# A change to a kernel

A Trainium2 kernel in raw Bass. Each change is traced through the code before it is run; then its result is given, and at the end why.

## The inputs

From the reference program:

~~~python
D_MODEL = 1024
BATCH = 1
SEQ = 1024
DEPTH = 1
ATT_HEADS = 8
HEAD_DIM = 64
D_ATT = ATT_HEADS * HEAD_DIM
Q_BLOCK = 128
ATT_SCALE = HEAD_DIM ** -0.5
FORGET_BIAS_MEAN = 2.0
D_CONV = 256
CONV_WIDTH = 31
POOL_WINDOWS = (2, 4, 8, 16)
N_POOL = len(POOL_WINDOWS)
POOL_GROUP = 64
D_POOL = N_POOL * POOL_GROUP
D_MIX = D_ATT + D_CONV + D_POOL
D_IN = 3 * D_ATT + ATT_HEADS + 2 * D_CONV + D_POOL
D_FF = 2816
FFN_CONV_WIDTH = 3
EPS = 1e-6
NEG = -1e30
DEPTH_2 = 2
CHUNK = 64
N_A_LAYERS = DEPTH_2 // 2
N_B_LAYERS = DEPTH_2 - N_A_LAYERS
RET_HEADS = 8
RET_QK_DIM = D_MODEL // RET_HEADS
RET_V_DIM = 2 * RET_QK_DIM
RET_QK_WIDTH = RET_HEADS * RET_QK_DIM
RET_WIDTH = RET_HEADS * RET_V_DIM
RET_IN_WIDTH = 2 * RET_QK_WIDTH + 2 * RET_WIDTH
DIFF_HEADS = 8
DIFF_HEAD_DIM = D_MODEL // (2 * DIFF_HEADS)
DIFF_V_DIM = 2 * DIFF_HEAD_DIM
DIFF_QK_WIDTH = DIFF_HEADS * 2 * DIFF_HEAD_DIM
DIFF_WIDTH = DIFF_HEADS * DIFF_V_DIM
DIFF_IN_WIDTH = DIFF_QK_WIDTH + DIFF_WIDTH
def setup_inputs(seed=0):
    out = dict(first_inputs(seed))
    for name, value in second_inputs(seed + 1).items():
        if name != "x":
            out[name + "_2"] = value
    return out
def setup_inputs(seed=0):
    import zlib
    import numpy as np
    out = dict(_drawn_inputs(seed))
    spreads = {}
    factors = {'q_norm_g': 7.245,
     'k_norm_g': 6.254,
     'conv_ln_g': 4.063,
     'conv_ln_b': 3.712,
     'post_norm_2': 2.973,
     'kv_norm_2': 3.611,
     'lam_q2_2': 24.224,
     'lam_k2_2': 200.0,
     'sub_norm_b_2': 105.061,
     'lam_k1_2': 3.436}
    for name, (base, spread) in spreads.items():
        noise = np.random.default_rng([zlib.crc32(name.encode()), seed]).standard_normal(out[name].shape)
        drawn = base * np.exp(spread * noise) if base else spread * noise
        out[name] = __import__('jax').numpy.asarray(drawn.astype(out[name].dtype))
    for name, factor in factors.items():
        out[name] = (out[name] * factor).astype(out[name].dtype)
    return out
~~~

## The kernel

This version passes the check below. Parts that the changes do not touch are left out, as marked.

~~~python
from contextlib import ExitStack
import math
import numpy as np
import concourse.bass as bass
from concourse import mybir
from concourse.alu_op_type import AluOpType as ALU
F32 = mybir.dt.float32
F32R = mybir.dt.float32r
BF16 = mybir.dt.bfloat16
ACT = mybir.ActivationFunctionType
AX = mybir.AxisListType.X
P = 128
S = 1024
D = 1024
KT = D // P
NB = S // P
# ... lines 17 to 19 left out
ATT_PAIRS = 4
# ... lines 21 to 23 left out
RET_HEADS = 8
DIFF_HEADS = 8
LAMBDA_INIT = 0.8 - 0.6 * math.exp(-0.3 * 1)
UNIT = 2048
# ... lines 28 to 44 left out
U_MIX = 0
U_ATT = 4
U_WO = U_ATT + 2 * ATT_PAIRS
# ... lines 48 to 50 left out
U_RET = U_FFN + 3 * FF_GROUPS
U_DIFF = U_RET + 4 * RET_HEADS
# ... lines 53 to 55 left out
def build(nc, io, counts, stop=None):
    made = {"pe": {}, "act": {}, "dve": {}}
    with ExitStack() as ctx:
# ... lines 59 to 67 left out
        A = at("A", [P, KT, S], F32, 0)
# ... lines 69 to 74 left out
        WH = [at(f"WH{n}", [P, UNIT], F32R, (112 + 8 * n) * K) for n in range(2)]
        WL = [at(f"WL{n}", [P, UNIT], F32R, (128 + 8 * n) * K) for n in range(2)]
# ... lines 77 to 100 left out
        PB = [ps("PB0", 1024), ps("PB1", 1024)]
        TBB, OBB = ps("TBB", 1024), ps("OBB", 1024)
        TB = [TBB[:, 0:HALF], TBB[:, HALF:1024]]
        OB = [OBB[:, 0:HALF], OBB[:, HALF:1024]]
        def sem(name):
            return ctx.enter_context(nc.semaphore(name))
        pe_done, act_done, dve_done = sem("pe_done"), sem("act_done"), sem("dve_done")
        raw_full = [sem("raw_full0"), sem("raw_full1")]
        hi_full = [sem("hi_full0"), sem("hi_full1")]
        gain_in = sem("gain_in")
        gain_out = sem("gain_out")
        unit_split = sem("unit_split")
        unit_begun = sem("unit_begun")
        loaded = sem("loaded")
        x_in = [sem(f"x_in{n}") for n in range(4)]
        tabs = sem("tabs")
        spilled = sem("spilled")
        reloaded = sem("reloaded")
        x_again = [sem(f"x_again{n}") for n in range(4)]
        stored = sem("stored")
        conv_taps = sem("conv_taps")
        pooled = sem("pooled")
        swapped = sem("swapped")
        swapped_first = [sem(f"swapped_first{n}") for n in range(4)]
        cleared = sem("cleared")
# ... lines 126 to 155 left out
            def mark(self, name):
                assert name not in self.names, name
                self.names[name] = len(self.names) + 1
                return 1
        def at_mark(x, other, name, i=None):
            got = counts.get(other, {}).get(x.phase)
            if got is None:
                return 1
            base, per, names = got
            return base + names[name] if i is None else i * per + (base + names[name])
# ... lines 166 to 186 left out
        def low_part(dve, n, i=None, per=0):
            s = n % 2
            full = 16 * (n // 2 + 1) if i is None else i * (8 * per) + 16 * (n // 2 + 1)
            dve.e.wait_ge(raw_full[s], full)
            dve.e.wait_ge(hi_full[s], full)
            dve.e.tensor_tensor(WL[s][:, :], RAW[:, :], WH[s][:, :].bitcast(F32),
                                ALU.subtract).then_inc(unit_split, 1)
        def dense(pe, out, slot, tile, xh, xl, name, nk=KT, koff=0, kstride=P, toff=1024,
                  woff=0, start=True, stop=True):
            last = None
            for h in range(2):
                for k in range(nk):
                    if pe.tiles_of and h == 0:
                        pe.e.wait_ge(dve_done, tile_ready(pe, k))
                    c = woff + tile * toff + k * kstride
                    last, first = mm3(pe, out[:, h * HALF:(h + 1) * HALF],
                                      WH[slot][:, c:c + P], WL[slot][:, c:c + P],
                                      xh[:, koff + k, h * HALF:(h + 1) * HALF],
                                      xl[:, koff + k, h * HALF:(h + 1) * HALF],
                                      start and k == 0, stop and k == nk - 1)
                    if pe.fresh:
                        first.then_inc(unit_begun, 1)
                        pe.fresh = False
            pe.tiles_of = None
            if name:
                last.then_inc(pe_done, pe.mark(name))
        def dense_unit(pe, outs, slot, xh, xl, names, order=range(KT), each=None, begun=False):
# ... lines 214 to 237 left out
        def halves(pe, out, w, x, name, start=True, stop=True):
            for h in range(2):
                mm = pe.e.matmul(out[:, h * HALF:(h + 1) * HALF], w, x[:, h * HALF:(h + 1) * HALF],
# ... lines 241 to 350 left out
        def post_a_act(act, ph):
            total_act(act, ph, rbn)
            for k in range(KT):
                act.e.wait_ge(dve_done, at_mark(act, "dve", f"add{k}"))
                act.e.activation(HH[:, k, :], A[:, k, :], ACT.Copy).then_inc(act_done, act.mark(f"hi{k}"))
                if k >= 4:
                    act.e.wait_ge(pe_done, done_in("pe", "diff_first", f"new{k - 4}"))
                act.e.activation(sqn[:, k % 4, :], A[:, k, :], ACT.Square).then_inc(
                    act_done, act.mark(f"again{k}"))
                if k % 2:
                    act.e.dma_start(xs_pieces()[k // 2], A[:, k - 1:k + 1, :]).then_inc(spilled, 16)
        def post_dve(dve, ph, gain, xr_of, split):
# ... lines 363 to 368 left out
            for k in range(KT):
                if k >= 2:
                    dve.e.wait_ge(dve_done, at_mark(dve, "dve", f"add{k - 2}"))
# ... lines 372 to 376 left out
                dve.e.tensor_tensor(A[:, k, :], tmn[:, k % 2, :], xr_of(k), ALU.add).then_inc(dve_done, dve.mark(f"add{k}"))
# ... lines 378 to 381 left out
        def post_b_act(act, ph):
            total_act(act, ph, rbn)
            for n in range(4):
                act.e.wait_ge(dve_done, at_mark(act, "dve", f"add{2 * n + 1}"))
                act.e.dma_start(io["out"].rearrange("(k p) s -> p k s", p=P)[:, 2 * n:2 * n + 2, :],
                                A[:, 2 * n:2 * n + 2, :]).then_inc(stored, 16)
# ... lines 388 to 390 left out
        def spill(act):
            act.e.dma_start(io["xs"].rearrange("(k p) s -> p k s", p=P), A[:, :, :]).then_inc(spilled, 16)
        def idle(x, ph):
            x.start(ph)
        def high_tile(act, k):
            act.e.activation(HH[:, k, :], A[:, k, :], ACT.Copy).then_inc(act_done, act.mark(f"hi{k}"))
        def low_tile(dve, k):
            dve.e.wait_ge(act_done, at_mark(dve, "act", f"hi{k}"))
            dve.e.tensor_tensor(HL[:, k, :], A[:, k, :], HH[:, k, :].bitcast(F32),
                                ALU.subtract).then_inc(dve_done, dve.mark(f"lo{k}"))
        def out_pe(pe, ph, u0, after, order):
            pe.start(ph, after)
            dense_unit(pe, PB, u0 % 2, HH, HL, ((None, "d0"), (None, "d1")), order, None, True)
            for m in range(2, KT):
                if m % 2 == 0:
                    slot = unit(pe, u0 + m // 2)
                if m >= 2:
                    pe.e.wait_ge(dve_done, at_mark(pe, "dve", f"y{m - 2}"))
# ... lines 409 to 418 stand in the diff
                act.e.dma_start(XRB[:, 6, :], xs_pieces()[3][:, 0, :]).then_inc(x_again[3], 16)
                act.e.dma_start(xr7[:, :], xs_pieces()[3][:, 1, :]).then_inc(x_again[3], 16)
            for k in range(KT):
                square_act(act, k, lambda k: f"y{k}")
        def out_dve(dve, ph, u0, add, nth=0):
            dve.start(ph)
            if add:
                dve.e.wait_ge(reloaded, 16 * nth)
            low_part(dve, u0 + 1)
            for m in range(KT):
                dve.e.wait_ge(pe_done, at_mark(dve, "pe", f"d{m}"))
                if add or m < 2:
                    ins = dve.e.tensor_tensor(A[:, m, :], A[:, m, :], PB[m % 2][:, :], ALU.add)
                else:
                    ins = dve.e.tensor_copy(A[:, m, :], PB[m % 2][:, :])
                ins.then_inc(dve_done, dve.mark(f"y{m}"))
                if m % 2 == 0 and m and u0 + m // 2 + 1 < NU:
                    low_part(dve, u0 + m // 2 + 1)
                if m >= 2:
                    sum_dve(dve, m - 1)
            sum_dve(dve, KT - 1)
# ... lines 440 to 457 left out
        def mix_pe(pe, ph):
            pe.start(ph, "norm1")
            slot = unit(pe, U_MIX)
            dense_unit(pe, PB, slot, HH, HL, ((None, "p0"), (None, "p1")))
            slot = unit(pe, U_MIX + 1)
            pe.e.wait_ge(act_done, at_mark(pe, "act", "us0"))
            dense(pe, PB[0], slot, 0, HH, HL, "b0")
            pe.e.wait_ge(act_done, at_mark(pe, "act", "us1"))
            dense(pe, PB[1], slot, 1, HH, HL, "b1")
            slot = unit(pe, U_MIX + 2)
# ... lines 468 to 471 left out
            slot = unit(pe, U_MIX + 3)
# ... lines 473 to 479 left out
        def mix_act(act, ph):
            act.start(ph)
            act.e.wait_ge(dve_done, at_mark(act, "dve", "z3"))
            for g in range(4):
                r = 64 * (g % 2)
                act.e.dma_start(pw[r:r + 64, g // 2, r:r + 64], io["pw"][g]).then_inc(pooled, 16)
            for c in range(2):
                act.e.wait_ge(pe_done, at_mark(act, "pe", f"p{c}"))
                act.e.activation(us[:, c, 16:], PB[c][:, :], ACT.Copy).then_inc(act_done, act.mark(f"us{c}"))
# ... lines 489 to 502 left out
        def mix_dve(dve, ph):
# ... lines 504 to 519 left out
            def add(dst, a, b, name, lo=0):
# ... lines 521 to 566 left out
            e.tensor_scalar(ga[:, 0, :], PB[0][0:8, :], p_("bf")[0:8], None, ALU.add).then_inc(dve_done, dve.mark("gate_z"))
# ... lines 568 to 576 left out
            e.tensor_tensor_scan(gb[:, 0, :], gb[:, 1, :], ga[:, 0, :], 0.0, ALU.add, ALU.add).then_inc(dve_done, dve.mark("g_c8"))
# ... lines 578 to 589 left out
        DB, AO = OB[1], OB[0]
# ... lines 591 to 593 left out
        kN = work("kN", [P, S], F32, 12 * K)
        qh = work("qh", [P, S], F32R, 0)
        kh = work("kh", [P, S], F32R, 4 * K)
# ... lines 597 to 614 left out
        xr = work("xr", [P, HALF], F32, 54 * K)
        sqd = work("sqd", [P, P], F32, 56 * K)
        DIFF_PLAN = [[("g", 0, 0, 4)], [("g", 0, 4, 8)], [("g", 1, 0, 8)], [("q", 0, 0, 8)], [("q", 1, 0, 8)],
# ... lines 618 to 623 stand in the diff
        def transposes(pe, dst, src, blocks, name):
            for c, b in enumerate(blocks):
                mm = pe.e.transpose(dst[:, c * P:(c + 1) * P], src(b), c_("ident"))
            mm.then_inc(pe_done, pe.mark(name))
        def project(pe, part, i, u0, ahead, freed, bank=DB, begun=False):
            x, h, k0, k1 = part
            u, tile = WHERE[x]
            n = u0 + u + (0 if x == "g" else 2 * ahead)
            if (x, h, k0) in (("q", 0, 0), ("v", 0, 0)) and not begun:
                unit(pe, n, i, 2)
            if k0 == 0 and freed:
                freed()
            for k in range(k0, k1):
# ... lines 637 to 639 left out
                mm, first = mm3(pe, bank[:, :], WH[n % 2][:, c:c + P], WL[n % 2][:, c:c + P],
# ... lines 641 to 646 left out
            if k1 == KT:
                mm.then_inc(pe_done, pe.mark(f"D{x}{h}"))
# ... lines 649 to 652 left out
        def attend_pe(pe, i, forget, plan, u0, more, fill=None):
# ... lines 654 to 709 left out
            def values(t):
# ... lines 711 to 713 left out
                if forget:
                    for c in range(2):
                        pe.e.wait_ge(dve_done, at_mark(pe, "dve", f"pt{c}_{t}_{g}", i))
                    for b in range(t + 1):
                        for c in range(2):
                            rows = slice(64 * c, 64 * c + 64)
                            mm = pe.e.matmul(AO[rows, 0:P], vt[:, b, rows], (PT0, PT1)[c][:, b, :],
                                             start=b == 0, stop=b == t, skip_group_check=True)
                else:
                    pe.e.wait_ge(dve_done, at_mark(pe, "dve", f"pt0_{t}_{g}", i))
                    for b in range(t + 1):
                        mm = pe.e.matmul(AO[:, 0:P], PT0[:, b, :], vt[:, b, :], start=b == 0, stop=b == t,
# ... lines 726 to 809 left out
        def rope_half_act(act, x, h, i, bank=DB, first=False):
            act.e.wait_ge(pe_done, at_mark(act, "pe", f"D{x}{h}", i))
            act.e.activation(rope_buffers(x, h, i, first)[0], bank[:, :], ACT.Copy).then_inc(act_done, act.mark(f"raw{x}{h}"))
        def rope_half_dve(dve, x, h, i, first=False):
            raw, turned = rope_buffers(x, h, i, first)
            e, cols, dst = dve.e, slice(h * HALF, (h + 1) * HALF), qN if x == "q" else kN
            nth = 64 * (2 * "qk".index(x) + h + 1)
# ... lines 817 to 820 left out
            else:
                e.wait_ge(swapped, i * 256 + nth)
            e.tensor_tensor(turned, turned, sind[:, cols], ALU.mult).then_inc(dve_done, dve.mark(f"{x}{h}s"))
            e.wait_ge(dve_done, at_mark(dve, "dve", f"{x}{h}s", i))
            e.tensor_tensor(dst[:, cols], dst[:, cols], turned, ALU.add).then_inc(dve_done, dve.mark(f"{x}{h}T"))
        def value_half_act(act, h, i, bank=DB):
            act.e.wait_ge(pe_done, at_mark(act, "pe", f"Dv{h}", i))
            act.e.activation(vF[:, h * HALF:(h + 1) * HALF], bank[:, :], ACT.Copy).then_inc(
                act_done, act.mark(f"rawv{h}"))
        def attend_act(act, i, forget, plan, more, block_out=None, early=(), fill=None):
# ... lines 831 to 838 left out
            def root_of(t):
                if forget and more:
# ... lines 841 to 843 left out
            def halves_out(t):
                for x, h in ended(plan, t, "qkvg"):
                    if x == "g" or not more:
                        continue
                    elif x == "v":
                        value_half_act(act, h, i)
                    elif forget:
# ... lines 851 to 858 left out
            def row_out(t):
                e.wait_ge(pe_done, at_mark(act, "pe", f"pv{t}", i))
                if forget:
                    e.activation(oT[:, t * P:(t + 1) * P], AO[:, 0:P], ACT.Copy).then_inc(act_done, act.mark(f"o{t}"))
                else:
                    e.wait_ge(dve_done, at_mark(act, "dve", f"r{t}", i))
                    e.activation(ot[:, t, :], AO[:, 0:P], ACT.Copy, scale=small[:, 6, t:t + 1]).then_inc(
                        act_done, act.mark(f"o{t}"))
            for t in range(NB):
                if t == 0:
                    for c in range(2):
                        exps(0, c)
                    for g in range(2):
                        e.wait_ge(pe_done, at_mark(act, "pe", f"vt{g}", i))
                        e.activation(vt[:, 4 * g:4 * g + 4, :], TB[g][:, :].rearrange("p (b n) -> p b n", n=P),
                                     ACT.Copy).then_inc(act_done, act.mark(f"vt{g}"))
# ... lines 875 to 885 stand in the diff
                for k in early[t] if t < len(early) else ():
                    if not forget and k == 0:
                        e.wait_ge(pe_done, at_mark(act, "pe", "Dg1", i))
# ... lines 889 to 896 stand in the diff
                if not (more and True):
                    row_out(t)
                    if block_out and t + 1 < NB:
                        block_out(t)
                elif block_out and t:
                    block_out(t - 1)
# ... lines 903 to 906 left out
            if more and forget:
                e.wait_ge(dve_done, at_mark(act, "dve", "Nq1", i))
                e.activation(qT[:, :], qN[:, :], ACT.Copy, scale=0.125).then_inc(act_done, act.mark("cq"))
            if block_out:
                if more:
                    row_out(NB - 1)
                block_out(NB - 1)
            halves_out(NB if forget else NB + 1)
            if forget and more:
                row_out(NB - 1)
        def attend_dve(dve, i, forget, plan, u0, more, early=(), fill=None):
# ... lines 918 to 922 left out
            def weights(t):
# ... lines 924 to 931 left out
                else:
# ... lines 933 to 935 left out
                    for g in range(1 if t < 4 else 2):
                        cols = slice(g * HALF, min(n, g * HALF + HALF))
                        e.scalar_tensor_tensor(E0[:, cols], E1[:, cols], small[:, 8, t:t + 1], E0[:, cols],
                                               ALU.mult, ALU.add).then_inc(dve_done, dve.mark(f"w{t}_{g}"))
# ... lines 940 to 965 left out
            for t in range(NB):
                if forget and not more and t in PART_ROWS[True]:
# ... lines 968 to 979 left out
                if not forget and more and t == NB - 1:
# ... lines 981 to 986 left out
                if more and t == 4:
                    low_part(dve, u0 + 3, i, 2)
            if forget and not more:
                part_dve(dve, NB)
            if more:
                if forget:
                    e.wait_ge(dve_done, at_mark(dve, "dve", "Nk1", i))
                    e.tensor_copy(kT[:, :], kN[:, :]).then_inc(dve_done, dve.mark("ck"))
                low_part(dve, u0 + 4, i, 2)
        def low_scores(dve, i):
# ... lines 997 to 999 left out
            dve.e.wait_ge(act_done, at_mark(dve, "act", "ck", i))
            dve.e.tensor_tensor(kl[:, :], kN[:, :], kh[:, :].bitcast(F32),
# ... lines 1002 to 1008 stand in the diff
            n = PART_ROWS[forget].index(t)
            return n // 2, slice(n % 2 * HALF, (n % 2 + 1) * HALF)
        def part_pe(pe, t, forget):
# ... lines 1012 to 1019 left out
            elif forget:
# ... lines 1021 to 1037 left out
                    mm3(pe, PB[m][:, half], WH[n % 2][:, c:c + P], WL[n % 2][:, c:c + P],
                        HH[:, k, half], HL[:, k, half], start, False)
        def part_act(act, t):
# ... lines 1041 to 1049 stand in the diff
            if t == PART_ROWS[True][0]:
                dve.e.wait_ge(reloaded, 16)
            dve.e.tensor_tensor(A[:, m, half], A[:, m, half], DB[:, :], ALU.add).then_inc(
                dve_done, dve.mark(f"part{t}"))
        def first_pe(pe, ph, forget, u0):
# ... lines 1055 to 1057 left out
            slot = unit(pe, u0)
# ... lines 1059 to 1061 left out
            dense_unit(pe, PB, slot, HH, HL, (("Dq0", "Dq1"), ("Dk0", "Dk1")), range(KT),
# ... lines 1063 to 1079 left out
            else:
# ... lines 1081 to 1083 left out
                for b in range(NB):
                    mm = pe.e.matmul(AO[:, b:b + 1], rbx[:, b * P:(b + 1) * P], mean1[:, 0:1], start=True, stop=True)
                mm.then_inc(pe_done, pe.mark("rtok"))
# ... lines 1087 to 1089 left out
        def first_act(act, ph, forget):
            act.start(ph)
            if forget:
                first_norms_act(act)
                act.e.wait_ge(dve_done, at_mark(act, "dve", "Nq1"))
                act.e.activation(qT[:, :], qN[:, :], ACT.Copy, scale=0.125).then_inc(act_done, act.mark("cq"))
# ... lines 1096 to 1106 left out
            act.e.activation(qh[:, :], qN[:, :], ACT.Copy, scale=0.125).then_inc(act_done, act.mark("cq"))
            act.e.wait_ge(dve_done, at_mark(act, "dve", "k1T"))
            act.e.activation(kh[:, :], kN[:, :], ACT.Copy).then_inc(act_done, act.mark("ck"))
            act.e.wait_ge(pe_done, at_mark(act, "pe", "rtok"))
            act.e.activation(rtok[:, :], AO[:, 0:NB], ACT.Copy).then_inc(act_done, act.mark("rtok"))
        FIRST = [("q", 0), ("q", 1), ("k", 0), ("k", 1)]
        def first_norms_act(act):
            e = act.e
            def half(n):
# ... lines 1116 to 1118 left out
                e.activation((qN if x == "q" else kN)[:, h * HALF:(h + 1) * HALF], bank, ACT.Copy).then_inc(
# ... lines 1120 to 1143 left out
        def first_dve(dve, ph, forget, u0):
            dve.start(ph)
            low_part(dve, u0 + 1)
            if forget:
                taps(dve, range(8, 10))
# ... lines 1149 to 1154 left out
            for n, (x, h) in enumerate(FIRST):
                if not forget:
                    rope_half_dve(dve, x, h, None, True)
                    continue
                cols, dst = slice(h * HALF, (h + 1) * HALF), qN if x == "q" else kN
# ... lines 1160 to 1177 stand in the diff
        def taps(dve, js):
            for d in js:
                wd = p_("dw", CONV_W - 1 - d, 1)
                if d == 0:
                    ins = dve.e.tensor_scalar(cacc[:, 0, :], hc[:, 0, :], wd, p_("dwb", 0, 1), ALU.mult, ALU.add)
                else:
                    dve.e.wait_ge(dve_done, done_in("dve", *tap_before[0]))
                    ins = dve.e.scalar_tensor_tensor(cacc[:, 0, d:], hc[:, 0, 0:S - d], wd, cacc[:, 0, d:],
                                                     ALU.mult, ALU.add)
                ins.then_inc(dve_done, dve.mark(f"tap{d}"))
                tap_before[0] = (dve.phase, f"tap{d}")
        tap_before = [None]
        def conv_pe(pe, t):
# ... lines 1191 to 1193 left out
            if t in (0, 2):
                if h:
                    pe.e.wait_ge(act_done, at_mark(pe, "act", "crt0"))
                for c in range(2):
                    mm = pe.e.matmul(DB[:, :], ones[:, :], cacc[:, c, half], start=c == 0, stop=c == 1)
                mm.then_inc(pe_done, pe.mark(f"cm{h}"))
            elif t in (1, 3):
                pe.e.wait_ge(act_done, at_mark(pe, "act", f"csq{h}1"))
                for c in range(2):
                    mm = pe.e.matmul(DB[:, :], ones[:, :], csq[:, c, :], start=c == 0, stop=c == 1)
                mm.then_inc(pe_done, pe.mark(f"cv{h}"))
        def conv_act(act, t):
# ... lines 1206 to 1211 left out
            elif t in (1, 3):
# ... lines 1213 to 1218 left out
            elif t == 5:
# ... lines 1220 to 1224 left out
                for c in range(2):
                    e.wait_ge(act_done, at_mark(act, "act", f"csilu{c}"))
                    e.activation(ch[:, c, :], cacc[:, c, :], ACT.Copy).then_inc(act_done, act.mark(f"chi{c}"))
        def conv_dve(dve, t):
            e = dve.e
            if t in (0, 2):
                h, half = t // 2, slice(t // 2 * HALF, (t // 2 + 1) * HALF)
                e.wait_ge(pe_done, at_mark(dve, "pe", f"cm{h}"))
                for c in range(2):
                    e.scalar_tensor_tensor(cacc[:, c, half], DB[:, :], -1.0 / 256, cacc[:, c, half],
                                           ALU.mult, ALU.add).then_inc(dve_done, dve.mark(f"cen{h}{c}"))
# ... lines 1236 to 1246 left out
        CONV_OUT = [OBB, TBB]
        def conv_out_pe(pe):
# ... lines 1249 to 1251 left out
            for c in range(2):
# ... lines 1253 to 1255 left out
                for h in range(2):
                    half = slice(h * HALF, (h + 1) * HALF)
                    for k in range(2):
                        w = slice(k * 256 + c * P, k * 256 + (c + 1) * P)
                        mm, _ = mm3(pe, CONV_OUT[c][:, half], pwh[:, w], pwl[:, w], ch[:, k, half], cl[:, k, half],
# ... lines 1261 to 1354 left out
        def ffn_pe(pe, ph, steps, u0, n=None):
# ... lines 1356 to 1363 left out
            def body(i):
                for s, (what, half) in enumerate(steps):
                    if what == "up":
                        for j in range(2):
                            slot = unit(pe, u0 + offs[s] + j, i, 6)
# ... lines 1369 to 1375 left out
                    else:
                        slot = unit(pe, u0 + offs[s], i, 6)
# ... lines 1378 to 1396 left out
        def ffn_act(act, ph, steps, u0, j0, n=None):
# ... lines 1398 to 1446 left out
        def ffn_dve(dve, ph, steps, u0, j0, n=None):
# ... lines 1448 to 1458 left out
            def body(i):
                for s, (what, half) in enumerate(steps):
# ... lines 1461 to 1480 left out
                    for j in range(2):
                        if j == 0 and i is None:
                            low_part(dve, u0 + 1)
                        for b, (x, buf) in enumerate((("g", G), ("v", V))):
                            tile = j0 + s + j + FF_TILES * b
                            dve.e.wait_ge(act_done, at_mark(dve, "act", f"a{x}{s}_{j}", i))
                            for t, name in ((1, f"c1{x}{s}_{j}"), (0, f"c{x}{s}_{j}")):
                                d = 2 - t
                                e.scalar_tensor_tensor(buf[:, j, d:], PB[b][:, 0:S - d],
                                                                tap(tile, t, i), buf[:, j, d:],
                                                                ALU.mult, ALU.add).then_inc(dve_done, dve.mark(name))
# ... lines 1492 to 1519 left out
        def gain_store(act, i, r):
            act.e.wait_ge(dve_done, at_mark(act, "dve", f"gain{r}1", i))
            act.e.dma_start(io["gu"][gained_unit(i, r)].rearrange("u p n -> p (u n)"), gs[:, :]).then_inc(gain_out, 16)
# ... lines 1523 to 1537 left out
        SM = work("SM", [P, NB, P], F32, 8 * K)
        kt = work("kt", [P, NB, P], F32, 12 * K)
        tmpr = work("tmpr", [P, S], F32, 12 * K)
        yH = work("yH", [P, 2, S], F32R, 0)
        yL = work("yL", [P, 2, S], F32R, 8 * K)
        vR = work("vR", [P, 2, S], F32, 16 * K)
        on = work("on", [P, NB, 256], F32, 16 * K)
# ... lines 1545 to 1550 left out
        RET_OUT = [PB[0], PB[1]] + [TBB, OBB] * 3
        def ret(n, i):
            a = CON["ret"][0] + n
            return c_("ret", 5 * (RET_HEADS - 1) + n, 1) if i is None else con[:, bass.ds(i * 5 + a, 1)]
# ... lines 1555 to 1566 stand in the diff
                                    k == 0, k == KT - 1)
# ... lines 1568 to 1574 stand in the diff
                    pe.e.wait_ge(dve_done, at_last(pe, "dve", "y1", i))
                dense_unit(pe, PB, slot, HH, HL, ((None, "q"), (None, "k")))
                slot = unit(pe, u0 + 1, i, 4)
                if i is not None:
                    pe.e.wait_ge(dve_done, at_last(pe, "dve", f"y{KT - 1}", i))
                dense(pe, OBB, slot, 0, HH, HL, "v0")
                pe.e.wait_ge(dve_done, at_mark(pe, "dve", "qT", i))
                dense(pe, PB[0], slot, 1, HH, HL, "v1")
# ... lines 1583 to 1585 left out
                for c in range(NB):
                    mm = pe.e.matmul(PB[1][:, c * P:(c + 1) * P], rk[:, c * P:(c + 1) * P],
                                     rq[:, c * P:(c + 1) * P], start=True, stop=True)
                mm.then_inc(pe_done, pe.mark("ST"))
# ... lines 1590 to 1595 left out
                slot = unit(pe, u0 + 2, i, 4)
                gate(0, 0, slot, i)
                pe.e.wait_ge(act_done, at_mark(pe, "act", "vt1_1", i))
                for c in range(4):
                    mm = pe.e.matmul(PB[0][:, c * 256:(c + 1) * 256], kt[:, c, :], vr[:, c, :],
                                     start=True, stop=True)
                mm.then_inc(pe_done, pe.mark("U0"))
                pe.e.wait_ge(dve_done, at_mark(pe, "dve", "SM", i))
                for c in range(4, 7):
                    mm = pe.e.matmul(PB[1][:, (c - 4) * 256:(c - 3) * 256], kt[:, c, :], vr[:, c, :],
                                     start=True, stop=True)
                mm.then_inc(pe_done, pe.mark("U1"))
                gate(0, 1, slot, i)
                for h in range(2):
                    pe.e.wait_ge(dve_done, at_mark(pe, "dve", ("st4", "st7")[h], i))
                    for c in range(4 * h, 4 * h + 4):
                        dst = PB[h][:, (c % 4) * 256:(c % 4 + 1) * 256]
                        mm = pe.e.matmul(dst, SM[:, c, :], vr[:, c, :], start=True, stop=c == 0)
                        if c:
                            mm = pe.e.matmul(dst, rq[:, c * P:(c + 1) * P], st[:, c - 1, :],
                                             start=False, stop=True)
                    mm.then_inc(pe_done, pe.mark(f"O{h}"))
                gate(1, 0, slot, i)
                for f in range(2):
                    for g in range(2):
# ... lines 1621 to 1639 stand in the diff
                body(i, U_RET)
            pe.start("ret_last")
            body(None, U_WOA)
        def ret_act(act, ph):
# ... lines 1644 to 1646 left out
            def gate(f, h, i):
                part = sgr[:, f, h * HALF:(h + 1) * HALF]
                act.e.wait_ge(dve_done, at_mark(act, "dve", f"ge{f}{h}", i))
                e.activation(part, part, ACT.Silu).then_inc(act_done, act.mark(f"g{f}{h}"))
            def turned_values(f, i):
                for g in range(2):
                    act.e.wait_ge(pe_done, at_mark(act, "pe", f"vt{f}_{g}", i))
                    e.activation(vr[:, 4 * g:4 * g + 4, f * P:(f + 1) * P],
                                 TB[g][:, :].rearrange("p (b n) -> p b n", n=P), ACT.Copy).then_inc(
                                     act_done, act.mark(f"vt{f}_{g}"))
            def body(i):
                for g in range(2):
                    act.e.wait_ge(pe_done, at_mark(act, "pe", f"kt{g}", i))
                    e.activation(carry[:, g:g + 1], epsc[:, 0:1], ACT.Copy)
                    e.activation(kt[:, 4 * g:4 * g + 4, :], TB[g][:, :].rearrange("p (b n) -> p b n", n=P),
                                          ACT.Copy, scale=ret(1, i)).then_inc(act_done, act.mark(f"kt{g}"))
                turned_values(0, i)
                turned_values(1, i)
                gate(0, 0, i)
                gate(0, 1, i)
# ... lines 1667 to 1670 left out
                for f in range(2):
                    gate(1, f, i)
                    act.e.wait_ge(dve_done, at_mark(act, "dve", f"yt{f}_1", i))
                    e.activation(yH[:, f, :], yt[:, f, :], ACT.Copy).then_inc(act_done, act.mark(f"hi{f}"))
# ... lines 1675 to 1678 left out
            e.dma_start(cosd[:, :], io["tabs"][2]).then_inc(tabs, 16)
            e.dma_start(sind[:, :], io["tabs"][3]).then_inc(tabs, 16)
# ... lines 1681 to 1684 left out
        def rope(dve, src, dst, cos, sin, tmp, rows, name, i):
# ... lines 1686 to 1693 left out
            e.tensor_tensor(dst, dst, tmp[:, :], ALU.add).then_inc(dve_done, dve.mark(f"{name}T"))
# ... lines 1695 to 1701 left out
        def ret_dve(dve, ph):
# ... lines 1703 to 1728 left out
            def gate(f, h, i):
                e.wait_ge(pe_done, at_mark(dve, "pe", f"g{f}{h}", i))
                cols = slice(h * HALF, (h + 1) * HALF)
                e.tensor_tensor(sgr[:, f, cols], OB[h][:, :], rbx[:, cols], ALU.mult).then_inc(
                    dve_done, dve.mark(f"ge{f}{h}"))
            def body(i, u0):
# ... lines 1735 to 1765 left out
                for f in range(2):
# ... lines 1767 to 1774 left out
                    e.tensor_tensor(yL[:, f, :], yt[:, f, :], yH[:, f, :].bitcast(F32), ALU.subtract).then_inc(dve_done, dve.mark(f"lo{f}"))
# ... lines 1776 to 1778 left out
                for m in range(KT):
                    dve.e.wait_ge(pe_done, at_mark(dve, "pe", f"d{m}", i))
                    e.tensor_tensor(A[:, m, :], A[:, m, :], RET_OUT[m][:, :], ALU.add).then_inc(dve_done, dve.mark(f"y{m}"))
                    if m == 1:
                        low_part(dve, u0 + 4, i, 4)
# ... lines 1784 to 1814 left out
        def diff_pe(pe, ph):
            first_pe(pe, ph + "_first", False, U_DIFF)
            pe.start(ph)
            pe.iters = DIFF_HEADS - 1
# ... lines 1819 to 1825 stand in the diff
                def block_out(t):
                    e.wait_ge(act_done, at_mark(act, "act", f"o{t}", i))
# ... lines 1828 to 1831 left out
                    if t == NB - 1:
                        e.wait_ge(act_done, at_mark(act, "act", f"ss{NB - 1}", i))
                        e.activation(small[:, 10, :], small[:, 9, :], ACT.Ln, scale=1.0 / P,
                                     bias=epsc[:, 0:1]).then_inc(act_done, act.mark("ln"))
# ... lines 1836 to 1842 stand in the diff
                        cols = slice(g * HALF, (g + 1) * HALF)
                        e.wait_ge(dve_done, at_mark(act, "dve", f"at{g}"))
                        e.activation(HH[:, k, cols], A[:, k, cols], ACT.Copy).then_inc(
# ... lines 1846 to 1851 left out
            act.start(ph + "_last")
            body(None, False)
# ... lines 1854 to 1860 stand in the diff
                e.wait_ge(spilled, 16 + 64)
                e.wait_ge(act_done, at_mark(dve, "act", "silu", i))
                for g in range(2):
                    e.wait_ge(pe_done, at_mark(dve, "pe", f"ot{g}", i))
                    e.scalar_tensor_tensor(
                        A[:, tile_of(i, DIFF_HEADS), g * HALF:(g + 1) * HALF].rearrange("p a n -> p (a n)"),
                        TB[g][:, :], tinyp[:, 5:6], sg[:, g * HALF:(g + 1) * HALF],
                        ALU.mult, ALU.mult).then_inc(dve_done, dve.mark(f"at{g}"))
                if not more:
                    k = DIFF_HEADS - 1
                    for g in range(2):
                        cols = slice(g * HALF, (g + 1) * HALF)
                        e.wait_ge(act_done, at_mark(dve, "act", f"hi{k}_{g}"))
                        e.tensor_tensor(HL[:, k, cols], A[:, k, cols], HH[:, k, cols].bitcast(F32),
                                        ALU.subtract).then_inc(dve_done, dve.mark(f"lo{k}_0" if g == 0 else f"lo{k}"))
            first_dve(dve, ph + "_first", False, U_DIFF)
# ... lines 1877 to 1885 left out
        def _(sp):
            for n in range(4):
                sp.dma_start(A[:, 2 * n:2 * n + 2, :],
                             io["xT"].rearrange("(k p) s -> p k s", p=P)[:, 2 * n:2 * n + 2, :]).then_inc(x_in[n], 16)
            sp.dma_start(RAW[:, :], io["units"][0]).then_inc(raw_full[0], 16)
# ... lines 1891 to 2016 left out
        def _(e):
            act = Engine(e, "act")
            e.dma_start(par[:, :], io["par"]).then_inc(loaded, 16)
            e.dma_start(con[:, :], io["con"]).then_inc(loaded, 16)
# ... lines 2021 to 2025 left out
            if STOP > 3:
                out_act(act, "w_out", True)
# ... lines 2028 to 2041 left out
        def _(e):
# ... lines 2043 to 2045 left out
            e.memset(epsc[:, :], EPS).then_inc(dve_done, dve.mark("eps"))
            e.memset(mean1[:, :], 1.0 / P).then_inc(dve_done, dve.mark("mean1"))
            norm_dve(dve, "norm1", "norm1", lows=(U_MIX,))
# ... lines 2049 to 2055 stand in the diff
                ret_tabs_dve(dve, "norm_a")
                ret_dve(dve, "ret")
                post_dve(dve, "post_a", "post_a", lambda k: XR[:, k, :], True)
            if STOP > 6:
                diff_dve(dve, "diff")
                out_dve(dve, "w_out_b", U_WOB, False)
# ... lines 2062 to 2166 left out
def program(new, arrays, stop=None):
    counts = {}
    for _ in range(2):
        nc = new("TRN2", target_bir_lowering=False, num_devices=1)
        io = {n: nc.dram_tensor(n, a.shape, F32, kind="ExternalInput").ap() for n, a in arrays.items()}
        io["out"] = nc.dram_tensor("out", (D, S), F32, kind="ExternalOutput").ap()
        io["xs"] = nc.dram_tensor("xs", (D, S), F32, kind="Internal").ap()
        io["gu"] = nc.dram_tensor("gu", (2 * DIFF_HEADS, P, UNIT), F32, kind="Internal").ap()
# ... lines 2175 to 2187 left out
~~~

## The check

Each version is built for the chip and then run in the instruction-level simulator with its race detector on. The run must end, and the outputs must be finite and agree with the reference within bounds. A version can fail by a data race, a semaphore race, a deadlock, NaN or inf, wrong values, a read of memory that it has not written, or a refusal by the build. The simulator fills memory that was never written with NaN and refuses most reads of bytes that still belong to an earlier tile. The race detector takes semaphore waits and drains, with what follows from them, as order. Queue order serves between TensorE's matmuls and transposes, except in the row-tile case below; on another engine it does not order a compute instruction's write after an earlier compute instruction's read, whatever the distance. It also counts as data races, when nothing orders them, two engines on one PSUM bank and 32-partition quadrant, reads included; two matmuls from different row tiles of one tiling mode into one bank and quadrant; and two Pool instructions in which different Q7 cores both read or both write the same 16 partitions, the cores being counted from each operand's start partition. A wait on an engine's compute instruction covers its earlier compute instructions. Most reads of SBUF or PSUM bytes last written under another tensor's name are refused, padding included.

## Change 1, to the kernel above

~~~diff
--- before.py
+++ after.py
@@ -409,10 +409,7 @@
                 dense(pe, PB[m % 2], slot, m % 2, HH, HL, f"d{m}")
         def out_act(act, ph, add):
             act.start(ph)
-            if add:
-                act.e.dma_start(A[:, 2:KT, :], io["xT"].rearrange("(k p) s -> p k s", p=P)[:, 2:KT, :]).then_inc(
-                    reloaded, 16)
-            else:
+            if not add:
                 act.e.wait_ge(spilled, 16 + 64)
                 for n in range(3):
                     act.e.dma_start(XRB[:, 2 * n:2 * n + 2, :], xs_pieces()[n]).then_inc(x_again[n], 16)
@@ -618,6 +615,7 @@
                      [("k", 0, 0, 8)], [("k", 1, 0, 8)], [("v", 0, 0, 8)], [("v", 1, 0, 2)], [("v", 1, 2, 8)]]
         ATT_PLAN = [[("q", 0, 0, 8)], [("q", 1, 0, 8)], [("k", 0, 0, 4)], [("k", 0, 4, 8)],
                     [("k", 1, 0, 4)], [("k", 1, 4, 8)], [("v", 0, 0, 4)], [("v", 0, 4, 8)], [("v", 1, 0, 8)]]
+        LAST_PLAN = [[("g", 0, 0, 8)], [("g", 1, 0, 8)]] + [[] for _ in range(8)]
         WHERE = {"q": (0, 0), "k": (0, 1), "g": (1, 0), "v": (1, 1)}
         def ended(plan, t, names):
             return [(x, h) for x, h, _, k1 in plan[t] if k1 == KT and x in names]
@@ -875,11 +873,12 @@
                 if not forget and more and t == NB - 1:
                     e.wait_ge(dve_done, at_mark(act, "dve", "q1T", i))
                     e.activation(qh[:, :], qN[:, :], ACT.Copy, scale=0.125).then_inc(act_done, act.mark("cq"))
-                    e.wait_ge(dve_done, at_mark(act, "dve", "k1T", i))
-                    e.activation(kh[:, :], kN[:, :], ACT.Copy).then_inc(act_done, act.mark("ck"))
                 halves_out(t)
                 if t and more and True:
                     row_out(t - 1)
+                if not forget and more and t == NB - 1:
+                    e.wait_ge(dve_done, at_mark(act, "dve", "k1T", i))
+                    e.activation(kh[:, :], kN[:, :], ACT.Copy).then_inc(act_done, act.mark("ck"))
                 root_of(t)
                 if fill:
                     fill(t)
@@ -889,8 +888,8 @@
                     high_tile(act, k)
                 if not more and not forget and t in PART_ROWS[False]:
                     part_act(act, t)
-                if not more and forget and t == 4:
-                    reload_act(act)
+                if not more and forget and t in RELOADS:
+                    reload_act(act, t)
                 if t + 1 < NB:
                     exps(t + 1, 0)
                     exps(t + 1, 1)
@@ -1002,7 +1001,7 @@
                                 ALU.subtract).then_inc(dve_done, dve.mark("kl"))
         HEADS = {True: ATT_PAIRS, False: DIFF_HEADS}
         MIX_EARLY = ((6,), (7,), (0,), (1,), (2,))
-        DIFF_EARLY = ((), (), (0, 1), (2, 3), (4, 5), (6,))
+        DIFF_EARLY = ((), (0,), (1, 2), (3,), (4,), (5,), (6,))
         PARTS = {True: (U_WO, (6, 7, 0, 1)), False: (U_WOB, (0, 1, 2, 3))}
         PART_ROWS = {True: (5, 6, 7, 8), False: (4, 5, 6, 7)}
         def part_of(t, forget):
@@ -1041,9 +1040,12 @@
             m, half = part_of(t, False)
             act.e.wait_ge(pe_done, at_mark(act, "pe", f"part{t}"))
             act.e.activation(A[:, m, half], DB[:, :], ACT.Copy).then_inc(act_done, act.mark(f"part{t}"))
-        def reload_act(act):
-            act.e.wait_ge(dve_done, at_mark(act, "dve", "lo1"))
-            act.e.dma_start(A[:, 0:2, :], io["xT"].rearrange("(k p) s -> p k s", p=P)[:, 0:2, :]).then_inc(reloaded, 16)
+        RELOADS = {4: ("lo1", 0), 5: ("lo2", 2), 6: ("lo2", 6), 7: ("clo1", 4)}
+        def reload_act(act, t):
+            ready, k = RELOADS[t]
+            act.e.wait_ge(dve_done, at_mark(act, "dve", ready))
+            act.e.dma_start(A[:, k:k + 2, :], io["xT"].rearrange("(k p) s -> p k s", p=P)[:, k:k + 2, :]).then_inc(
+                reloaded, 16)
         def part_dve(dve, t):
             m, half = part_of(t, True)
             dve.e.wait_ge(pe_done, at_mark(dve, "pe", f"part{t}"))
@@ -1160,18 +1162,19 @@
                 dve.e.wait_ge(act_done, at_mark(dve, "act", f"rr{x}{h}"))
                 dve.e.scalar_tensor_tensor(dst[:, cols], dst[:, cols], p_(f"{x}g"), rbf[n % 2][:, :],
                                            ALU.mult, ALU.mult).then_inc(dve_done, dve.mark(f"N{x}{h}"))
-                if n < 3:
+                if n < 2:
                     taps(dve, range(10 + n, 11 + n))
+                elif n == 2:
+                    low_part(dve, u0 + 2)
             if forget:
                 dve.e.wait_ge(dve_done, at_mark(dve, "dve", "Nk1"))
                 dve.e.tensor_copy(kT[:, :], kN[:, :]).then_inc(dve_done, dve.mark("ck"))
             else:
                 dve.e.wait_ge(spilled, 16 + 64)
                 low_scores(dve, None)
-            low_part(dve, u0 + 2)
-            if forget:
-                taps(dve, range(13, DVE_TAPS))
-        DVE_TAPS = 14
+            if not forget:
+                low_part(dve, u0 + 2)
+        DVE_TAPS = 12
         CONV_PIECES = [(d, c, max(lo, d), lo + HALF) for c in (1, 0) for d in range(0 if c else DVE_TAPS, CONV_W)
                        for lo in (0, HALF)]
         CONV_OPS = 2 * len(CONV_PIECES) - 2
@@ -1555,12 +1558,12 @@
         def ret_pe(pe, ph):
             pe.start(ph, "ffn_last")
             pe.iters = RET_HEADS - 1
-            def gate(f, h, slot, i):
-                if f:
+            def gate(f, h, slot, i, k0=0, k1=KT):
+                if f and k0 == 0:
                     pe.e.wait_ge(dve_done, at_mark(pe, "dve", f"ge0{h}", i))
-                elif i is not None:
+                elif i is not None and k0 == 0:
                     pe.e.wait_ge(dve_done, at_last(pe, "dve", f"ge1{h}", i))
-                for k in range(KT):
+                for k in range(k0, k1):
                     c = f * 1024 + k * P
                     mm, first = mm3(pe, OB[h][:, :], WH[slot][:, c:c + P], WL[slot][:, c:c + P],
                                     HH[:, k, h * HALF:(h + 1) * HALF], HL[:, k, h * HALF:(h + 1) * HALF],
@@ -1568,7 +1571,8 @@
                     if pe.fresh:
                         first.then_inc(unit_begun, 1)
                         pe.fresh = False
-                mm.then_inc(pe_done, pe.mark(f"g{f}{h}"))
+                if k1 == KT:
+                    mm.then_inc(pe_done, pe.mark(f"g{f}{h}"))
             def body(i, u0):
                 slot = unit(pe, u0, i, 4)
                 if i is not None:
@@ -1621,19 +1625,21 @@
                         pe.e.wait_ge(dve_done, at_mark(pe, "dve", f"yt0_{g}" if f else f"on{4 * g + 3}", i))
                         transposes(pe, TB[g], lambda b: on[:, b, f * P:(f + 1) * P],
                                    range(4 * g, 4 * g + 4), f"ot{f}_{g}")
+                        if f == 0 and g == 0:
+                            gate(1, 1, slot, i, 0, 2)
                     if f == 0:
-                        gate(1, 1, slot, i)
+                        gate(1, 1, slot, i, 2, KT)
                 slot = unit(pe, u0 + 3, i, 4)
                 pe.e.wait_ge(dve_done, at_mark(pe, "dve", "lo0", i))
                 for m in range(2):
                     dense(pe, RET_OUT[m], slot, m, yH, yL, None, nk=1, toff=P, stop=False)
+                pe.e.wait_ge(dve_done, at_mark(pe, "dve", "yt1_1", i))
+                dense(pe, RET_OUT[2], slot, 2, yH, yL, None, nk=1, toff=P, stop=False)
                 pe.e.wait_ge(dve_done, at_mark(pe, "dve", "lo1", i))
-                for m in range(2):
+                for m in range(3):
                     dense(pe, RET_OUT[m], slot, m, yH, yL, f"d{m}", nk=1, koff=1, woff=1024, toff=P, start=False)
-                for m in range(2, KT):
-                    if m == 2:
-                        pe.e.wait_ge(dve_done, at_mark(pe, "dve", "yt1_1", i))
-                    elif m > 3:
+                for m in range(3, KT):
+                    if m > 3:
                         pe.e.wait_ge(dve_done, at_mark(pe, "dve", f"y{m - 2}", i))
                     dense(pe, RET_OUT[m], slot, m, yH, yL, f"d{m}", nk=2, kstride=1024, toff=P)
             with pe.e.Fori(0, RET_HEADS - 1) as i:
@@ -1819,7 +1825,7 @@
             with pe.e.Fori(0, DIFF_HEADS - 1) as i:
                 attend_pe(pe, i, False, DIFF_PLAN, U_DIFF, True)
             pe.start(ph + "_last")
-            attend_pe(pe, None, False, DIFF_PLAN, U_DIFF, False)
+            attend_pe(pe, None, False, LAST_PLAN, U_DIFF, False)
         def diff_act(act, ph):
             e = act.e
             def body(i, more):
@@ -1836,7 +1842,7 @@
                         e.wait_ge(act_done, at_mark(act, "act", "ln", i))
                         e.activation(small[:, 11, :], small[:, 10, :], ACT.Exp, scale=-0.5).then_inc(
                             act_done, act.mark("root"))
-                attend_act(act, i, False, DIFF_PLAN, more, block_out, () if more else DIFF_EARLY)
+                attend_act(act, i, False, DIFF_PLAN if more else LAST_PLAN, more, block_out, () if more else DIFF_EARLY)
                 if not more:
                     k = DIFF_HEADS - 1
                     for g in range(2):
@@ -1854,7 +1860,7 @@
         def diff_dve(dve, ph):
             e = dve.e
             def body(i, more):
-                attend_dve(dve, i, False, DIFF_PLAN, U_DIFF, more, () if more else DIFF_EARLY)
+                attend_dve(dve, i, False, DIFF_PLAN if more else LAST_PLAN, U_DIFF, more, () if more else DIFF_EARLY)
                 e.wait_ge(act_done, at_mark(dve, "act", "root", i))
                 e.tensor_tensor(ot[:, :, :], ot[:, :, :], small[:, 11, :].unsqueeze(2).to_broadcast([P, NB, P]),
                                 ALU.mult).then_inc(dve_done, dve.mark("on"))
@@ -2049,7 +2055,7 @@
             if STOP > 1: mix_dve(dve, "mix")
             if STOP > 2: att_dve(dve, "att")
             if STOP > 3:
-                out_dve(dve, "w_out", U_WO, True, 2)
+                out_dve(dve, "w_out", U_WO, True, 4)
                 norm_dve(dve, "norm2", "norm2", "summed")
             if STOP > 4: ffn(dve, ffn_dve, "tile")
             if STOP > 5:
~~~

### Trace

1. The hunks, in order.
 - `out_act`: the `A[:, 2:KT, :]` reload on `reloaded` is removed.
 - `LAST_PLAN` is new: both g halves in rows 0 and 1, eight empty rows after.
 - `attend_act`: the `ck` copy into kh moves behind `row_out(t - 1)`.
 - `attend_act`: `reload_act` now runs at rows 4 to 7 instead of row 4 only.
 - `DIFF_EARLY`: tiles 0 to 6 are spread over rows 1 to 6.
 - `RELOADS`: four DMAs into A tiles 0:2, 2:4, 6:8, 4:6, all on `reloaded`.
 - `first_dve`: taps 12 and 13 leave DVE, and `low_part(u0+2)` moves to n == 2 when forget. `DVE_TAPS` goes 14 to 12.
 - `ret_pe`: gate(1,1) is split at k = 2, and RET_OUT[2]'s first half is hoisted.
 - diff last head: PE, ACT and DVE all use `LAST_PLAN`.
 - `out_dve` of w_out: nth goes 2 to 4.

2. Total of `reloaded`. Old: one DMA at row 4 and one in `out_act`, total 32, with `wait_ge(reloaded, 16 * nth)` at 32. New: rows 4, 5, 6, 7, one DMA each, total 64, wait at 16*4 = 64. The count agrees, and all tiles 0:8 are covered (0:2, 2:4, 6:8, 4:6). The final wait is met only by all four DMAs.

3. Is the intermediate wait still exact? `part_dve` has `if t == PART_ROWS[True][0]: dve.e.wait_ge(reloaded, 16)`, at t = 5, in front of the add into A tile 0 (n = 0, m = 0, first half). It needs the first DMA, into A[:, 0:2]. Old: the second DMA stood in `out_act`, behind ACT's `row_out(7)`, which waits for pv7. PE issues pv7 only after `pt{c}_7`, DVE work of row 7, behind the row-5 wait in DVE's queue. So only one DMA could raise `reloaded` before the wait passed.

4. New: ACT at row 4 waits for lo1 and issues DMA 1. It then issues exps(5) and row_out(4). At row 5 come `halves_out(5)` (no output when more is false), the fill, perhaps a high tile (MIX_EARLY has no entry at 5), then `wait_ge(dve_done, lo2)` and DMA 2. MIX_EARLY = ((6,),(7,),(0,),(1,),(2,)) puts tile 2 in row 4, so lo2 is DVE work of row 4. The wait at part5 is reached under the `if forget and not more and t in PART_ROWS[True]` that opens row 5. So lo2 does not show that DVE has passed `reloaded >= 16`.

5. Does another ACT wait before DMA 2 supply that order? row_out(4) waits for pv4, which needs pt{c}_4, DVE work no later than row 4's weights. row_out(5) stands after `reload_act` in row 5, so it does not help. exps(5) needs PE scores and free E buffers, which point at row 4 or earlier. The fill `conv_act` at 5 makes csilu and chi; its waits are in left-out lines. The printed conv stages put DVE centring at 0 and 2 and the variance sums at 1 and 3, so its inputs come from rows before 5 as far as the lines show. No printed line orders DMA 2 after the DVE wait.

6. Consequence. With both DMAs in flight, 16 can be made of part of DMA 1 and part of DMA 2. The Trainium skill's DMA page states exactly this: two DMAs in flight sharing one semaphore let a wait pass before the earlier one has landed, each SDMA engine adding its own +1. Sharing the ACT queue gives no completion order. DMA 3 at row 6 also waits only for lo2; row_out(5) stands between. So the wait at 16 can be met by different increments. The kernel elsewhere uses separate semaphores for partial waits (`x_in[n]`, `x_again[n]`, `swapped_first[n]`), and whole totals where one semaphore is shared.

7. Are the reload targets free? Tiles 0:2 after lo1 and 6:8 after lo2 are past their splits, since 6 and 7 were split in rows 0 and 1. Tile 2 is split by lo2. Tile 3 belongs to the last pair; where its output is written before the split is in left-out lines, so this stays undecided. Tiles 4:6 wait for clo1, the last DVE split of the conv result, which itself follows chi1.

8. `LAST_PLAN`. Dg1 now ends in row 1; `if not forget and k == 0` waits for Dg1 at row 1, because DIFF_EARLY puts tile 0 there. Same row, and PE's gate matmuls do not need that new HH tile 0, so no cycle shows. HH is overwritten only after Dg1, hence after the last gate read. Tiles 0 to 3 are split by row 3, in front of part row 4, which uses those tiles first. The plan has ten rows, enough for `ended(plan, NB + 1, ...)` at index 9.

9. `ck` behind row_out(6). row_out(6) waits for pv6 and r6; neither needs kh of the next head. kl waits for ck in row 7 of the DVE body. No cycle appears.

10. Taps. DVE now does 8, 9 and then 10, 11 at n = 0, 1; range(DVE_TAPS, 31) gives Pool tap 12 upward, and `CONV_PIECES` derives from the same constant. low_part(u0+2) at n == 2 waits for the unit's raw and high loads; the PE side of the release is left out. It keeps its place after low_part(u0+1), so the `unit_split` order is kept.

11. `ret_pe`. gate(1,1) has k 0..1 and then 2..7 into OB[1], start only at k = 0, mark only at k1 == 8. The transposes between go to TB[1], another bank, so the open group survives. RET_OUT[2] = TBB starts after yt1_1, the DVE read of TB[1], which covers yt1_0. It is opened with start and finished in the second loop with start=False; RET_OUT[3] = OBB follows, and m > 3 keeps its y waits.

12. Ranking. The one concrete fault is `wait_ge(reloaded, 16)` at part5 with the row-5 DMA free to be in flight; it depends on the unseen conv_act waits not closing it. Tile 3 in the 2:4 reload is only a possibility. The forecast is a semaphore race on `reloaded`.

Verdict before the run: it fails with a semaphore race (chance of passing: 24 in 100).

### Result

The version failed with a semaphore race.

~~~text
SemaphoreRace: Activation (I-6715) increments semaphore 118:reloaded from 16 to 32 and is not ordered after DVE (I-8285)'s wait for it >= 16, which can be met by Activation (I-6698) (incremented it to 16) and also by this update: on hardware the wait may pass after either.
~~~

## Trying a fix

Steps 4 to 6 found it: I-6698 is ACT's row-4 reload, I-6715 its row-5 reload into `A[:, 2:4, :]`, and I-8285's wait is `part_dve`'s `wait_ge(reloaded, 16)`. ACT must see the first reload complete before issuing the second; later reloads then follow in queue order.

~~~diff
--- before.py
+++ after.py
@@ -1045,4 +1045,6 @@
             ready, k = RELOADS[t]
             act.e.wait_ge(dve_done, at_mark(act, "dve", ready))
+            if t == 5:
+                act.e.wait_ge(reloaded, 16)
             act.e.dma_start(A[:, k:k + 2, :], io["xT"].rearrange("(k p) s -> p k s", p=P)[:, k:k + 2, :]).then_inc(
                 reloaded, 16)
~~~

The increments of the reloads at rows 5, 6 and 7 now come after those that raised `reloaded` to 16, which makes the DVE wait exact. The total stays 64. ACT waits only for a transfer already issued, so no cycle arises and no mark moves. The remaining risk is a second fault: tile 3 may still be in use when tiles 2:4 are reloaded, and the new diff and retention orders rest partly on left-out lines. Chance of passing: 73 in 100.

The patched version failed with a data race.

~~~text
RaceCondition: Single-core race (core 0)
READ(pwh_80) without proper synchronization with prior op WRITE(A_49) that updates reloaded to 32, but this READ only waited on reloaded >= 16. The prior op is SDMA packets on HWDGE queue of Activation (qActDynamicHW) engines 0,1,2,3,4,5,6,7,8,9,10,11,12,13,14,15 (#7 on engine 0).
Prior Instruction I-6716 : ACT DMACopy wait:S[reloaded]>=16 out=[dt.float32@A_49_set+2048:[[8192, 128], [1024, 2], [1, 1024]]] in=[dt.float32@xT_set+262144:[[1024, 128], [131072, 2], [1, 1024]]] queue=qActDynamicHW mode=Copy oob_is_err=True cce_op=AluOpType.bypass single_packet=False ant_dge_precooked=True  update:S[reloaded]+=16
[cut]
~~~

### A second try, on top of the first

The first fault is gone: I-6716 carries the added wait for `reloaded` at 16, and a fault it hid now shows. I-6716 is the row-5 reload. Its offset 2048 in A is two tiles of 1024, so it writes tiles 2 and 3, and the read of `pwh_80` overlaps them: the projection weights share those bytes. `conv_out_pe` reads `pwh` with `ch` and `cl`, into OBB and TBB, which attention uses through row 7. Its call is left out, and so is the maker of `pwl`; the cut message does not name the reader. `lo2` covers tile 2's split only. The change moved this reload ahead from `out_act`, where the passing version reloaded these tiles. They need that place again; the count stays four, and row 6 becomes the first to need the wait at 16.

~~~diff
--- before.py
+++ after.py
@@ -410,4 +410,7 @@
         def out_act(act, ph, add):
             act.start(ph)
+            if add:
+                act.e.dma_start(A[:, 2:4, :], io["xT"].rearrange("(k p) s -> p k s", p=P)[:, 2:4, :]).then_inc(
+                    reloaded, 16)
             if not add:
                 act.e.wait_ge(spilled, 16 + 64)
@@ -1041,9 +1044,9 @@
             act.e.wait_ge(pe_done, at_mark(act, "pe", f"part{t}"))
             act.e.activation(A[:, m, half], DB[:, :], ACT.Copy).then_inc(act_done, act.mark(f"part{t}"))
-        RELOADS = {4: ("lo1", 0), 5: ("lo2", 2), 6: ("lo2", 6), 7: ("clo1", 4)}
+        RELOADS = {4: ("lo1", 0), 6: ("lo2", 6), 7: ("clo1", 4)}
         def reload_act(act, t):
             ready, k = RELOADS[t]
             act.e.wait_ge(dve_done, at_mark(act, "dve", ready))
-            if t == 5:
+            if t == 6:
                 act.e.wait_ge(reloaded, 16)
             act.e.dma_start(A[:, k:k + 2, :], io["xT"].rearrange("(k p) s -> p k s", p=P)[:, k:k + 2, :]).then_inc(
~~~

Tiles 2:4 are again reloaded where the passing version did it, so the weights stay intact for their readers. Three reloads in the rows and one in `out_act` still make 64, and the wait at 16 still precedes every later increment. The main risk is that tiles 6:8 or 4:6 also lie under live convolution buffers, whose offsets are left out; the `clo1` wait suggests that 4:6 holds `cacc`. The diff and retention hunks remain untested. Chance of passing: 66 in 100.

The patched version passed the check.

The pass confirms that both faults are cured, though the patched version was not run on a chip. The overlap of the 2:4 reload with rows 5 to 7 is given up. Whether "row 6 becomes the first to need the wait at 16" is not shown: `row_out(5)` waits for pv5, which likely follows DVE's wait already. The try guessed at where the weights are read. No run tested the diff and retention hunks alone.

## Why change 1 failed

Two rules decide the case. An increment that a `>=` wait does not count, but that could stand in for one that it counts, must be ordered after that wait, or after the increments that it counts. The message applies it, and the Trainium skill's DMA page agrees: two in-flight DMAs sharing a semaphore let a wait pass early. Before the change, the second DMA stood in `out_act`, behind `row_out(7)`, whose pv7 needs DVE's row 7 weights, likely behind the row 5 wait.

The second fault has its own rule: a DMA may overwrite bytes only after the last read of every tensor that shares them. Tiles 2:4 hold convolution weights besides the tile that `lo2` splits. The old place, after attention, likely came behind their last reader.

A chip could be harmed: the add could read parts of A that have not landed (not run).

The trace in hindsight. The forecast was right about the semaphore race. Step 6 decided it, resting on steps 3 to 5. Step 5 rested on left-out lines: the waits in `conv_act` and in `exps(5)`; the first message settles that neither orders the second DMA after DVE's wait. Step 7 left tile 3 open and looked at the split of the tiles, not at other tensors on those bytes; the second run shows that the 2:4 reload was a real second fault. The patched version passed with 6:8 and 4:6 still reloaded in rows 6 and 7. The last sentence of step 6 was too wide: `rope_half_dve` waits on the shared `swapped` at `i * 256 + nth`, where `nth` is 64, 128, 192 or 256, so not every wait on a shared semaphore is for a whole total. Step 10 guessed that Pool runs the remaining taps, which the runs do not settle.

To carry over. When DMAs sharing a semaphore are moved earlier, check every intermediate wait on it, not only the final total. Order each later DMA after the wait at the lower value or after the completion that it counts, or use another semaphore. Then check that every tensor on the target bytes has had its last read, not only the one named by the nearest wait.
